# A change to a kernel

A Trainium2 kernel in raw Bass. Each change is traced through the code before it is run; then its result is given, and at the end why.

## The inputs

From the reference program:

~~~python
D_MODEL = 1024
BATCH = 1
SEQ = 512
DEPTH = 2
DEC_BATCH = 8
DEC_SEQ = 16
PAST_LEN = 1024
CHUNK = 64
N_META = 16
Q_BLOCK = 128
EPS = 1e-6
MLA_HEADS = 8
QK_NOPE = 64
QK_ROPE = 32
V_HEAD = 64
Q_LORA = 256
KV_LORA = 128
ROPE_THETA = 10000.0
HG_HEADS = 4
HG_DK = 128
HG_DV = 128
D_FF = 2816
CONV_W = 3
MLA_WIDTH = MLA_HEADS * V_HEAD
HG_KW = HG_HEADS * HG_DK
HG_WIDTH = HG_HEADS * HG_DV
MIX_WIDTH = MLA_WIDTH + HG_WIDTH
IN_WIDTH = Q_LORA + KV_LORA + QK_ROPE + 2 * HG_KW + 2 * HG_WIDTH
kernel_name = 'hymba_mla_hgrn2_convglu_stream_step'
_drawn_inputs = setup_inputs
def setup_inputs(seed: int = 0) -> dict:
    key = jax.random.key(seed)
    ks = jax.random.split(key, 26)
    f32 = jnp.float32
    def nrm(k, shape, scale=1.0):
        return jax.random.normal(k, shape, f32) * scale
    def gain(k, shape):
        return 1.0 + 0.05 * jax.random.normal(k, shape, f32)
    return {
        'x_prompt': nrm(ks[0], (BATCH, SEQ, D_MODEL)),
        'x_sample': nrm(ks[1], (DEC_BATCH, DEC_SEQ, D_MODEL)),
        'cache_kv_latent': nrm(ks[2], (DEPTH, DEC_BATCH, PAST_LEN, KV_LORA)),
        'cache_k_rope': nrm(ks[3], (DEPTH, DEC_BATCH, PAST_LEN, QK_ROPE)),
        'state_hgrn': nrm(ks[4], (DEPTH, DEC_BATCH, HG_HEADS, HG_DK, HG_DV), 0.5),
        'state_ffn_conv': nrm(ks[5], (DEPTH, DEC_BATCH, CONV_W - 1, D_FF)),
        'meta_tokens': nrm(ks[6], (N_META, D_MODEL)),
        'w_in': nrm(ks[7], (DEPTH, D_MODEL, IN_WIDTH), D_MODEL ** -0.5),
        'norm_mix_pre': gain(ks[8], (DEPTH, D_MODEL)),
        'norm_mix_post': gain(ks[9], (DEPTH, D_MODEL)),
        'q_norm': gain(ks[10], (DEPTH, Q_LORA)),
        'kv_norm': gain(ks[11], (DEPTH, KV_LORA)),
        'w_uq': nrm(ks[12], (DEPTH, Q_LORA, MLA_HEADS * (QK_NOPE + QK_ROPE)), Q_LORA ** -0.5),
        'w_uk': nrm(ks[13], (DEPTH, KV_LORA, MLA_HEADS, QK_NOPE), KV_LORA ** -0.5),
        'w_uv': nrm(ks[14], (DEPTH, KV_LORA, MLA_HEADS, V_HEAD), KV_LORA ** -0.5),
        'hg_lower_bounds': 1.0 + 0.1 * jax.random.normal(ks[15], (DEPTH, HG_KW), f32),
        'hg_out_norm': gain(ks[16], (DEPTH, HG_DV)),
        'w_out': nrm(ks[17], (DEPTH, MIX_WIDTH, D_MODEL), MIX_WIDTH ** -0.5),
        'norm_ffn_pre': gain(ks[18], (DEPTH, D_MODEL)),
        'norm_ffn_post': gain(ks[19], (DEPTH, D_MODEL)),
        'w_ffn_up': nrm(ks[20], (DEPTH, D_MODEL, 2 * D_FF), D_MODEL ** -0.5),
        'ffn_conv_w': nrm(ks[21], (DEPTH, CONV_W, D_FF), CONV_W ** -0.5),
        'ffn_conv_b': nrm(ks[22], (DEPTH, D_FF), 0.01),
        'w_ffn_down': nrm(ks[23], (DEPTH, D_FF, D_MODEL), D_FF ** -0.5),
        'final_norm': gain(ks[24], (D_MODEL,)),
    }
def setup_inputs(seed=0):
    import zlib
    import numpy as np
    out = dict(_drawn_inputs(seed))
    spreads = {}
    factors = {'q_norm': 4.356, 'ffn_conv_b': 6.862}
    for name, (base, spread) in spreads.items():
        noise = np.random.default_rng([zlib.crc32(name.encode()), seed]).standard_normal(out[name].shape)
        drawn = base * np.exp(spread * noise) if base else spread * noise
        out[name] = __import__('jax').numpy.asarray(drawn.astype(out[name].dtype))
    for name, factor in factors.items():
        out[name] = (out[name] * factor).astype(out[name].dtype)
    return out
~~~

## The kernel

This version passes the check below. Parts that the changes do not touch are left out, as marked.

~~~python
from contextlib import ExitStack
import numpy as np
import concourse.bass as bass
from concourse import mybir
F32 = mybir.dt.float32
F32R = mybir.dt.float32r
U8 = mybir.dt.uint8
BF16 = mybir.dt.bfloat16
ALU = mybir.AluOpType
ACT = mybir.ActivationFunctionType
AX_X = mybir.AxisListType.X
P = 128
D = 1024
KD = D // P
DEPTH = 2
META = 16
# ... lines 17 to 20 left out
T = PT + SAMP
# ... lines 22 to 25 left out
HM, NOPE, ROPE, VH = 8, 64, 32, 64
QL, KL = 256, 128
HG = 4
FF = 2816
KF = FF // P
FH = KF // 2
# ... lines 32 to 37 left out
W_PIECE = 1024
W_HALF = W_PIECE // 2
N_IN, N_UQ, N_OUT = 20, 2, KD
P_UQ = N_IN
P_OUT = P_UQ + N_UQ
# ... lines 43 to 49 stand in the diff
NS = KF - NPL
G4 = 4
# ... lines 52 to 59 stand in the diff
_u = _p = P_UP + 2 * NPL
# ... lines 61 to 67 stand in the diff
T_HG = 0
T_LAT = T_HG + 4 * HG
T_UQ = T_LAT + 4
Q_NOPE = {2: (0, 1), 3: (2, 3), 6: (6, 7), 7: (4, 5)}
T_UK = T_UQ + HM
T_OUT = T_UK + HM // 2
T_UP = T_OUT + KD
TILES = T_UP + 2 * NPL
C_MIXPRE, C_MIXPOST, C_FFNPRE, C_FFNPOST = 0, 8, 16, 24
C_QN, C_KVN, C_HGN, C_LB0, C_LB1, C_FIN, C_CB, C_CW = 32, 34, 35, 36, 40, 44, 52, 74
NCOL = C_CW + 3 * KF
def build(nc, a):
    ctx = ExitStack()
# ... lines 81 to 86 stand in the diff
                sems[name] = ctx.enter_context(nc.semaphore(name))
            return sems[name]
        X = sb(ctx, "X", [P, KD, T])
        Y = sb(ctx, "Y", [P, KD, T])
        Hh = sb(ctx, "Hh", [P, KD, T], F32R)
        Hl = sb(ctx, "Hl", [P, KD, T], F32R)
        wraw = sb(ctx, "wraw", [P, RAW, W_PIECE])
        whi = sb(ctx, "whi", [P, SPL, W_PIECE], F32R)
        wlo = sb(ctx, "wlo", [P, SPL, W_PIECE], F32R)
# ... lines 96 to 104 left out
        cols = sb(ctx, "cols", [P, DEPTH, NCOL])
        lbs = sb(ctx, "lbs", [P, DEPTH, 2, HG])
# ... lines 107 to 177 left out
        ff = ExitStack()
        gw = ExitStack()
        gh_f = sb(gw, "gh_f", [P, G4, T])
        gl_f = sb(gw, "gl_f", [P, G4, T])
        gw.close()
# ... lines 183 to 191 stand in the diff
        Sf = sb(sw, "Sf", [P, 3, KH, HALF])
        sw.close()
        Sl = sb(tk, "Sl", [P, 3, KH, HALF], F32R)
        tk.close()
        ex = ExitStack()
        whi_x = sb(ex, "whi_x", [P, W_PIECE], F32R)
        wlo_x = sb(ex, "wlo_x", [P, W_PIECE], F32R)
        ex.close()
        ff.close()
        def chunk_no(l, c):
            return l * NS + c - NPL
        def unit_of(j, i):
            return j // NS * UNITS_L + U_PROD[j % NS + NPL] + i
        def product_of(u):
            return next(((c, u - u0) for c, u0 in U_PROD.items() if u0 <= u < u0 + PRODUCTS), None)
        def piece_of(u):
# ... lines 208 to 225 stand in the diff
                    parts, at = [], 0
                    for f in range(8 * (p - p0), 8 * (p - p0) + 8):
                        n, c = f // (c1 - c0), c0 + f % (c1 - c0)
                        b = FH * n + c % FH
                        s, x = S_DOWN[c // FH] + b // 8, P * (b % 8)
                        if parts and parts[-1][0] == s and parts[-1][2] == x:
                            parts[-1] = (s, parts[-1][1], x + P, parts[-1][3])
                        else:
                            parts.append((s, x, x + P, at))
                        at += P
                    return parts
            return [(stored(p), 0, W_PIECE, 0)]
# ... lines 238 to 244 stand in the diff
            loaded[_g] = (f"w_in{_s}", _count[_s])
            earlier[_g] = _holds[_s]
            _holds[_s] = _g
        ring, users = {}, {}
        _at, _in = 0, [None] * (2 * SPL)
        for _g in range(DEPTH * UNITS_L):
            if _g % UNITS_L == UNITS_L - 1:
                ring[_g], users[_g] = None, [_g - UNITS_L + 1 + U_PROD[KF - 1] + T1]
                continue
            _w = 1 if product_of(_g % UNITS_L) else 2
            _at += _at % _w
            ring[_g] = _at % (2 * SPL)
            _slots = [(_at + i) % (2 * SPL) for i in range(_w)]
# ... lines 258 to 261 left out
        def unit_in(w, x, g):
            if ring[g] is None:
                return x[:, :]
            c = W_HALF * (ring[g] % 2)
            return w[:, ring[g] // 2, c:c + (W_HALF if product_of(g % UNITS_L) else W_PIECE)]
# ... lines 267 to 270 left out
        def pair_of(g):
            k = product_of(g % UNITS_L)
            return k is not None and k[1] in PAIRS and ring[g + 1] == ring[g] + 1 and \
                any(g % UNITS_L in v and g % UNITS_L + 1 in v for v in split_after.values())
        def pair_in(w, g):
            return w[:, :, :].rearrange("p s c -> p (s c)")[:, W_HALF * ring[g]:W_HALF * ring[g] + W_PIECE]\
# ... lines 277 to 310 stand in the diff
            return l * (KD + 3 * NS) + n + 1
        def dve_took(l, c):
            return l * (NS + (NQ - 2) * KD + 3) + c - NPL + 1 + (group_of(c) - 1) * KD
        def pb(name):
            return ctx.enter_context(nc.psum_tensor(name, [P, 1024], F32))
# ... lines 316 to 323 left out
        def halves(ps, n=HALF, p0=0, p1=P):
            return ps[p0:p1, :].rearrange("p (a n) -> p a n", a=2)[:, :, 0:n]
# ... lines 326 to 339 left out
        for n in range(DEPTH * N_NORM + 1):
# ... lines 341 to 343 left out
        def sums(n):
# ... lines 345 to 363 left out
        def down_added(l, q, n):
            return l * (NS + (NQ - 2) * KD + 3) + GROUPS[q][1] - NPL + (q - 1) * KD + n + 1
# ... lines 366 to 376 left out
        def product_no(l, c, i):
            return chunk_no(l, c) * PRODUCTS + i + 1
        def unit_end(g):
            l, u = divmod(g, UNITS_L)
            if product_of(u):
                return "product", product_no(l, *product_of(u))
            for q, u0 in U_PASS.items():
# ... lines 384 to 386 left out
            t = u if u < P_UQ else T_UQ + 4 * (u - P_UQ) + 3 if u < P_OUT else T_OUT + u - P_OUT if u < P_UP else \
                T_UP + u - P_UP
            return "tile", l * TILES + t + 1
        split_after = {}
        _i = P_UP + 2 * NPL - 1
        for _u in range(U_PROD[NPL], UNITS_L):
            _w, _k = max(users[UNITS_L + _u]) - UNITS_L, product_of(_u)
            if _k and product_of(_w):
                _w += LATE[_k[1]]
            _i = max(_i, _w)
            split_after.setdefault(_i, []).append(_u)
# ... lines 398 to 429 left out
        def xh_slot(i, k):
            return (sq[:, k % 2, :], wff[:, k % 2, 0:T])[i == 2 * DEPTH and k % 4 >= 2]
        def xh_uses_before(i, x, k):
            u, v = 2 * KD * i + KD * x + k, KD * x + k
            if i < 2 * DEPTH or v < 2:
# ... lines 435 to 440 left out
        def cols_of(x):
            return slice(HALF * x, HALF * x + HALF)
# ... lines 443 to 446 left out
        def _(sp):
            def x_in(x, k):
                sp.dma_start(X[:, k, cols_of(x)], a["xT"][k, :, cols_of(x)]).then_inc(S(x_in_at(x, k)[0]), 16)
            def latents(l, b):
                sp.wait_ge(S("s_scores"), l * DB + b - 1)
                sp.dma_start(ckT[:, b % 2, :], a["ckT"][l, b]).then_inc(S(f"ck_in{b % 2}"), 16)
                for x in range(2):
                    sp.dma_start(cpe[64 + 32 * x:96 + 32 * x, b % 2, 0:512], a["cpe"][l, b][:, 512 * x:512 * x + 512])\
                        .then_inc(S(f"ck_in{b % 2}"), 16)
            def turned_rows(half):
                for i in range(4):
                    sp.dma_start(Y[64:96, 4 * half + i, :], q_turned[32 * i:32 * i + 32, :]).then_inc(S("q_rope"), 16)
            def key_rows(lo, hi, name):
# ... lines 460 to 473 stand in the diff
                    latents(l, 2)
                    for b in range(2, DB):
                        if b + 1 < DB:
                            latents(l, b + 1)
                        if b == 2:
                            sp.wait_ge(S("oa"), HM * (l + 1))
                        else:
                            sp.wait_ge(S("s_oa"), l * DB + b - 2)
                        sp.dma_start(ctok(b), a["ctok"][l, b]).then_inc(ctok_in(l, b)[0], 16)
                l = g // PIECES
                if g % PIECES == P_OUT + 2:
                    sp.wait_ge(S("sst_out0"), 32 * (l + 1))
                    sp.dma_start(wB, a["wB"][l]).then_inc(S("wB_in"), 16)
                    sp.wait_ge(S("roped"), 2 * l + 1)
                    turned_rows(0)
                    sp.dma_start(Y[96:100, 0:4, :], a["qrows"][:, 0:4, :]).then_inc(S("rows_first"), 16)
                if g % PIECES == P_OUT + 3:
                    sp.wait_ge(S("dec"), HG * (l + 1))
                    sp.wait_ge(S("kpe"), l + 1)
                    key_rows(0, 2, "rows_first")
                    sp.wait_ge(S("o"), HG * (l + 1))
                    key_rows(2, HM, "rows_rest")
                    sp.dma_start(Y[96:100, 4:8, :], a["qrows"][:, 4:8, :]).then_inc(S("rows_rest"), 16)
                    sp.wait_ge(S("roped"), 2 * l + 2)
                    turned_rows(1)
                p = g % PIECES
                if earlier[g] is not None:
                    sp.wait_ge(S("w_split"), earlier[g] // PIECES * UNITS_L + last_unit(earlier[g] % PIECES) + 1)
                if p == P_CHUNK[NPL]:
# ... lines 503 to 513 stand in the diff
                        sp.dma_start(sin4[32 * i:32 * i + 32, :], a["rope"][96:P, :]).then_inc(S("sin_in"), 16)
                if g == 0:
                    x_in(0, 1)
                if g == 1:
                    sp.dma_start(ones[:, :], a["ones"]).then_inc(S("ones"), 16)
                    for k in (3, 5, 7):
                        x_in(0, k)
                if g == 2:
                    for k in (1, 3, 5, 7):
                        x_in(1, k)
                    for t_, name in ((ident, "ident"), (mask_f, "masks"), (reset_f, "reset"), (ind_f, "ind")):
                        sp.dma_start(t_[:, :] if len(t_.shape) == 2 else t_[:, :, :], a[name]).then_inc(S("const"), 16)
            def y_out(x, k):
                sp.wait_ge(S("y_out" if x else "y_scaled"), k + 1)
                sp.dma_start(a["o_y"][k, :, cols_of(x)], Y[:, k, cols_of(x)]).then_inc(S("out"), 16)
# ... lines 529 to 535 left out
        def _(pool):
# ... lines 537 to 545 left out
            def add_turned(l, half):
# ... lines 547 to 551 left out
                pool.tensor_tensor(q_turned, tmp[:, 0, :], tmp[:, 1, :], ALU.add).then_inc(S("roped"), 1)
            def split_out(l, heads):
                pool.wait_ge(S("tile"), l * TILES + T_UQ)
                for h in heads:
                    n = l * HG + h
                    pool.wait_ge(S("ob"), n + 1)
                    pool.tensor_tensor(Hh[:, 4 + h, :], ob[:, h, :], zero[:, 0:1].broadcast_to([P, T]), ALU.add)\
# ... lines 559 to 561 left out
            def normalize(l):
                for u in range(NU):
                    h, j = UNITS[u]
                    n = unit_keys(j)
                    pool.wait_ge(S("inv_sum"), l * NU + u + 1)
# ... lines 567 to 598 stand in the diff
                        add_turned(l, 1)
                    decay_state(l, h)
                pool.wait_ge(S("s0_decayed"), HG * (l + 1))
                pool.wait_ge(S("q_rope"), 128 * (l + 1))
                pool.wait_ge(S("kpe"), l + 1)
                for i in range(4):
                    x, r = i // 2, i % 2
                    if l or i:
                        pool.wait_ge(S("qpe"), 4 * l + i)
                    pool.tensor_copy((acc, R)[x][64 + 32 * r:96 + 32 * r, 0:512].rearrange("p (b h t) -> p h b t", h=HM, t=DT),
                                           Y[64:96, :, PT + 64 * x:PT + 64 * x + 64].rearrange("p h (b t) -> p h b t", t=DT))\
                        .then_inc(S("qpe"), 1)
# ... lines 611 to 624 stand in the diff
                return pe.matmul(out, lhsT, rhs, start=start, stop=stop, skip_group_check=True)
            def tr(out, in_):
                n = in_.shape[0]
                return pe.transpose(out, in_, ident[0:n, 0:n])
            def norm_sum(n, ps):
# ... lines 630 to 647 left out
            def tile_free(tt):
                last = tt - 1
                while last >= 0 and PS(last) is not PS(tt):
# ... lines 651 to 654 left out
                elif last >= 0 and (PS(tt) is G[0] or PS(tt) is G[1]):
                    pe.wait_ge(S(f"evac{last % 2}"), slot_use(last))
            def tile(tt, chunks, rh, rl, ready=None, part=None, after=None):
                lo, hi = part or (0, len(chunks))
                if lo == 0:
                    tile_free(tt)
                for i in range(lo, hi):
                    g, c, k = chunks[i]
                    pe.wait_ge(S("w_split"), g + 1)
                    if ready is not None:
# ... lines 665 to 667 left out
                    for x in range(2):
                        o = bank(PS(tt), x)
                        cs = slice(HALF * x, HALF * x + HALF)
# ... lines 671 to 675 left out
                    if after is not None:
                        after(k)
            def in_tile(l, i, part=None, ready=None, after=None):
                g = l * UNITS_L + i
                tile(l * TILES + i, [(g, k * P, k) for k in range(KD)], Hh, Hl, ready, part, after)
            def half_tile(tt, chunks, rh, rl, x, part, done):
                for i in range(*part):
                    g, c, k = chunks[i]
                    pe.wait_ge(S("w_split"), g + 1)
# ... lines 685 to 701 left out
            def first_two(tt, g, base, i, halves_free, second_free, third_free, between):
                def third(x, k):
                    if not k and third_free[x] is not None:
                        pe.wait_ge(S(third_free[x][0]), third_free[x][1])
                    half_tile(tt + 2, [(g + 2, c * P, c) for c in range(KD)], Hh, Hl, x, (k, k + 1), "tile" if x else None)
                for x in range(2):
                    if x and second_free is None:
# ... lines 709 to 714 left out
                    for k in range(KD):
# ... lines 716 to 723 left out
                        if halves_free is None:
# ... lines 725 to 730 left out
            def chunk(l, c):
                j, s, q = chunk_no(l, c), c % 2, group_of(c)
                x_, y_, z_ = bank(G[s], 0), bank(G[s], 1), bank(WA, s)
                lo, hi = slice(0, KH), slice(KH, KD)
                a_, b_ = cols_of(0), cols_of(1)
                def product(i, to, h, m, start):
                    g = unit_of(j, i)
                    pe.wait_ge(S("w_split"), g + 1)
                    wh, wl = w_hi_of(g), w_lo_of(g)
                    for k in range(KH):
                        ws = slice(k * P, k * P + P)
# ... lines 742 to 745 left out
                if c - 2 >= max(GROUPS[q][0], NPL):
                    pe.wait_ge(S("gl"), 2 * (l * KF + c - 2) + 1)
# ... lines 748 to 753 left out
                product(B11, x_, Hh[:, lo, a_], Hl[:, lo, a_], True)
                product(B21, y_, Hh[:, hi, a_], Hl[:, hi, a_], True)
                if c == NPL:
                    pe.wait_ge(S("s_dve"), s_split(l, 0))
                pe.wait_ge(S("act_took"), act_took(l, c, 0))
                product(T2, x_, Sh[:, 1, :, :], Sl[:, 1, :, :], False)
                if c == NPL:
# ... lines 761 to 763 left out
                product(T3, z_, Sh[:, 2, :, :], Sl[:, 2, :, :], True)
                if c == NPL:
                    pe.wait_ge(S("s_dve"), s_split(l, 2))
                pe.wait_ge(S("act_took"), act_took(l, c, 1))
                product(T1, x_, Sh[:, 0, :, :], Sl[:, 0, :, :], False)
                pe.wait_ge(S("act_took"), act_took(l, c, 2))
                product(T4, z_, Hh[:, hi, b_], Hl[:, hi, b_], False)
                if c == NPL:
                    pe.wait_ge(S("s_dve"), s_split(l, 3))
                pe.wait_ge(S("dve_took"), dve_took(l, c))
                product(B22, x_, Hh[:, lo, b_], Hl[:, lo, b_], False)
            def down_pass(l, q):
                c0, c1 = GROUPS[q]
                nk = c1 - c0
                def block(n, i, to, x):
                    f = nk * n + i
                    g = l * UNITS_L + U_PASS[q] + f // 8
                    ws = slice(P * (f % 8), P * (f % 8) + P)
                    pe.wait_ge(S("w_split"), g + 1)
                    if n == 0 and x == 0:
                        pe.wait_ge(S("gl"), 2 * (l * KF + c0 + i) + 2)
                    wh, wl, h, m = w_hi_of(g)[:, ws], w_lo_of(g)[:, ws], gh[:, (c0 + i) % G4, :], gl[:, (c0 + i) % G4, :]
# ... lines 786 to 799 left out
                for n in range(3):
# ... lines 801 to 805 left out
                    elif n != 1:
                        pe.wait_ge(S("gl"), 2 * (l * KF + c1 - 2 + n // 2) + 1)
# ... lines 808 to 839 left out
            def level(l, h, lv):
# ... lines 841 to 857 left out
                for j in range(4):
                    cs = slice(META + P * j, META + P * j + P)
                    if m == 32:
                        for p0 in (0, 64):
                            c0 = META + P * j + p0
                            e = mm(WA[p0:p0 + m, bank + w * j + p0 // 2:bank + w * j + p0 // 2 + m], zk[:, c0:c0 + m],
                                   zq[:, c0 + m:c0 + 2 * m])
# ... lines 865 to 869 left out
                if m <= 8:
                    c = bank + 256 if m else 0
                    mm(WA[:, c:c + w], zk[:, PT:T], later(slice(PT, T), w))
                    c, w = c + w, META // 2 if m else META
                    e = mm(WA[:, c:c + w], zk[:, 0:P], later(slice(0, META), w))
# ... lines 875 to 1204 left out
        def _(act):
# ... lines 1206 to 1267 left out
            def w_high(l, u):
# ... lines 1269 to 1274 left out
                to, of = by_kind(w_hi_of(g), u, True), by_kind(raw_unit(g), u, False)
# ... lines 1276 to 1293 left out
            for l in range(DEPTH):
# ... lines 1295 to 1328 left out
                def q_nope(i):
                    tt = t0 + T_UQ + i
                    act.wait_ge(S("tile"), tt + 1)
                    for h in Q_NOPE[i]:
                        p0 = NOPE * (h % 2)
# ... lines 1334 to 1578 left out
                def conv_first(c):
                    act.wait_ge(S("ax"), l * KF + c + 1)
# ... lines 1581 to 1585 left out
                def silu(c):
                    act.wait_ge(S("conv"), l * KF + c + 1)
# ... lines 1588 to 1592 left out
                def g_high(c):
                    act.wait_ge(S("gl"), 2 * (l * KF + c) + 1)
# ... lines 1595 to 1623 left out
                def chunk(c, pending):
# ... lines 1625 to 1632 left out
                    act.wait_ge(S("ax"), l * KF + c)
# ... lines 1634 to 1645 left out
                    act.wait_ge(S("gl"), 2 * (l * KF + c) - 1)
# ... lines 1647 to 1649 left out
                for q, (c0, c1) in enumerate(GROUPS):
                    for c in range(max(c0, NPL), c1):
                        chunk(c, c - 1 if c > max(c0, NPL) else None)
                    last_c, u0, nk = max(c1 - 1, NPL - 1), U_PASS[q], c1 - c0
# ... lines 1654 to 1661 left out
                    for n in range(KD):
# ... lines 1663 to 1665 left out
                        if not q and n == 3:
                            s_high(Sh[:, 0, :, :], Sf[:, 0, :, :], 18)
                            act.wait_ge(S("tile"), t0 + T_UP + 2 * NPL)
# ... lines 1669 to 1702 left out
                def rstd_end(x):
                    act.wait_ge(S("sqh_summed"), 4 * KD * DEPTH + KD * (x + 1))
# ... lines 1705 to 1780 left out
            act.wait_ge(S("out"), 16 * (2 * DEPTH + 2 * KD))
        @block.vector
        def _(dve):
# ... lines 1784 to 1810 left out
            def add_square(n, k, first):
                c = squares(n) + k
                dve.wait_ge(S("sq"), c + 1)
                if first:
                    if sums(n):
                        dve.wait_ge(S("ssum"), sums(n))
# ... lines 1817 to 1852 left out
            def w_low(l, u):
                g = l * UNITS_L + u
                if g < DEPTH * UNITS_L:
                    dve.wait_ge(S("w_hi"), g + 1)
                    to, hi_ = (by_kind(t, u, True) for t in (w_lo_of(g), w_hi_of(g)))
                    of = by_kind(raw_unit(g), u, False)
# ... lines 1859 to 1915 left out
            for l in range(DEPTH):
# ... lines 1917 to 1975 left out
                def take_nope(i):
                    tt = t0 + T_UQ + i
                    dve.wait_ge(S("tile"), tt + 1)
                    for h in Q_NOPE[i]:
                        p0 = NOPE * (h % 2)
# ... lines 1981 to 2107 left out
                def take_head(h):
                    dve.wait_ge(S("oa"), l * HM + h + 1)
                    o, rows = G[0][0:VH, 512:1024], slice(64 * (h % 2), 64 * (h % 2) + 64)
# ... lines 2111 to 2144 left out
                for par in range(2):
                    rows = slice(64 * par, 64 * par + 64)
# ... lines 2147 to 2151 left out
                for h in range(3, HM):
# ... lines 2153 to 2155 left out
                    if h == 3:
                        w_low(l, SPL + P_UQ + 1)
# ... lines 2158 to 2165 left out
                def sample_norm(b):
                    m = ms[:, b % 2, :]
                    dve.wait_ge(S("s_exp"), l * DB + b + 1)
                    step(tt_(m[:, 6:7], m[:, 4:5], m[:, 5:6], ALU.add))
# ... lines 2170 to 2186 left out
                for par in range(2):
                    rows = slice(64 * par, 64 * par + 64)
# ... lines 2189 to 2194 left out
                for n in range(KD - 3):
                    add_square(n0 + N_MIXPOST, n, n == 0)
                    w_low(l, SPL + P_OUT + n)
# ... lines 2198 to 2208 left out
                w_low(l, P_UP)
                w_low(l, P_UP + 1)
# ... lines 2211 to 2216 left out
                w_low(l, P_UP + 2)
# ... lines 2218 to 2237 left out
                w_low(l, P_UP + 3)
                dve.wait_ge(S("rstd"), n0 + N_FFNPRE + 1)
                step(fill(ax[:, :, 0:2], 0.0))
                def conv_rest(c):
                    dve.wait_ge(S("silu"), 2 * (l * KF + c) + 1)
                    n_ = EXT - 2
                    for i in (1, 2):
                        did(stt(cc[:, 0:n_], ax[:, c % 2, i:i + n_], col(l, C_CW + i * KF + c), cc[:, 0:n_], ALU.mult, ALU.add),
# ... lines 2246 to 2255 left out
                def plain_v(c):
                    tt = t0 + T_UP + 2 * c + 1
                    d = two(tmp[:, c % 2, :])
                    dve.wait_ge(S("silu"), 2 * (l * KF + c) + 2)
# ... lines 2260 to 2262 left out
                def g_low(c):
                    dve.wait_ge(S("gh"), l * KF + c + 1)
                    did(tt_(gl[:, c % G4, :], tmp[:, c % 2, :], gh[:, c % G4, :], ALU.subtract), "gl")
                def times_v(c):
                    d = tmp[:, c % 2, :]
                    dve.wait_ge(S("silu"), 2 * (l * KF + c) + 2)
                    if group_of(c) == NQ - 1:
                        step(tt_(d, d, R[:, :], ALU.mult))
                    dve.wait_ge(S("product"), product_no(l, c, B22))
# ... lines 2272 to 2279 left out
                def s_sum(to, k, x, minus, plus=False):
                    did(stt(to, X[:, k, cols_of(x)], col(l, C_FFNPRE + k), minus, ALU.mult, ALU.add if plus else ALU.subtract),
# ... lines 2282 to 2284 left out
                w_low(l, P_UP + 4)
# ... lines 2286 to 2290 left out
                w_low(l, P_UP + 5)
                conv_rest(1)
                g_low(0)
# ... lines 2294 to 2297 left out
                w_low(l, P_UP + 6)
                g_low(1)
                conv_rest(2)
                plain_v(2)
                w_low(l, P_UP + 7)
# ... lines 2303 to 2306 left out
                def chunk(c, pending):
                    u0, s = U_PROD[c], c % 2
# ... lines 2309 to 2312 left out
                    if pending is not None:
                        conv_rest(pending)
                    lows(l, u0 + B11)
                    after(B21)
                    dve.wait_ge(S("act_took"), act_took(l, c, 0))
                    step(tt_(s_[:, 2:2 + HALF], bank(G[s], 1), p1, ALU.add))
                    step(tt_(s_[:, 2:2 + HALF], s_[:, 2:2 + HALF], R[:, cols_of(0)], ALU.mult))
                    if pending is not None:
                        times_v(pending)
                    lows(l, u0 + T2)
                    if pending is not None:
                        g_low(pending)
                    after(T1)
                    dve.wait_ge(S("act_took"), act_took(l, c, 2))
                    did(tt_(p7[:, :], p7[:, :], bank(G[s], 0), ALU.add), "dve_took")
                    lows(l, u0 + T1)
                    after(T4)
                    step(tt_(u2, u2, bank(WA, s), ALU.add))
# ... lines 2331 to 2333 left out
                for q, (c0, c1) in enumerate(GROUPS):
                    for c in range(max(c0, NPL), c1):
                        chunk(c, c - 1 if c > max(c0, NPL) else None)
                    last_c, u0, nk = max(c1 - 1, NPL - 1), U_PASS[q], c1 - c0
                    lows(l, u0 - 2)
                    if q:
                        conv_rest(last_c)
                        lows(l, u0 - 1)
# ... lines 2342 to 2347 stand in the diff
                        for x in range(2):
                            s_low(3 + x, Hl[:, 2 * x:2 * x + 2, cols_of(1)], s4_part(x),
# ... lines 2350 to 2356 stand in the diff
                            if q == 1:
                                dve.wait_ge(S("act_took"), down_copied(l, n))
                            y = Y[:, n, :]
                            did(tt_(two(y), two(y), halves(down_bank(n)), ALU.add), "dve_took")
                            if q == NQ - 2:
# ... lines 2362 to 2368 left out
                for n in range(3, KD):
                    dve.wait_ge(S("half_a"), AH * l + n + 1)
                    did(tt_(Y[:, n, cols_of(0)], Y[:, n, cols_of(0)], bank(half_bank(n, 0), 0), ALU.add), "y2")
# ... lines 2372 to 2374 left out
                def ffn_out_b(n):
                    dve.wait_ge(S("down"), down_no(l, NQ - 1, n))
                    did(tt_(Y[:, n, cols_of(1)], Y[:, n, cols_of(1)], bank(half_bank(n, 1), 1), ALU.add), "y2")
# ... lines 2378 to 2381 left out
                if l + 1 == DEPTH:
# ... lines 2383 to 2458 left out
def layouts(x):
# ... lines 2460 to 2479 left out
    for l in range(DEPTH):
        up = x["w_ffn_up"][l]
        av = np.stack([up[:, :FF].reshape(D, KF, P), up[:, FF:].reshape(D, KF, P)], 2).reshape(D, 2 * FF)
        uq = blocks(x["w_uq"][l][:, uq_cols])
        parts = [blocks(x["w_in"][l][:, in_cols]),
                 uq.reshape(2, 4, P, 256).transpose(0, 2, 1, 3).reshape(2, P, W_PIECE),
                 blocks(x["w_out"][l])]
        for hf in range(2):
            parts.append(blocks(av[:, hf * 2 * FH * P:(hf + 1) * 2 * FH * P]))
            dn = x["w_ffn_down"][l][hf * FH * P:(hf + 1) * FH * P].reshape(FH, P, KD, P)
            parts.append(dn.transpose(2, 0, 1, 3).reshape(FH, 8, P, P).transpose(0, 2, 1, 3).reshape(FH, P, W_PIECE))
        stream.append(np.concatenate(parts, 0))
    ins["wstream"] = np.stack(stream)
    ins["wA"] = np.concatenate([x["w_uk"].reshape(DEPTH, KL, 512), x["w_uv"].reshape(DEPTH, KL, 512)], 2)
    ins["wB"] = x["w_uk"].transpose(0, 3, 2, 1).reshape(DEPTH, NOPE, 1024)
    ins["ckT"] = x["cache_kv_latent"].transpose(0, 1, 3, 2)
    ins["cpe"] = x["cache_k_rope"].transpose(0, 1, 3, 2)
    ins["ctok"] = x["cache_kv_latent"].reshape(DEPTH, DB, PC, P, KL).transpose(0, 1, 3, 2, 4).reshape(DEPTH, DB, P, PAST)
    ins["s0"] = x["state_hgrn"].transpose(0, 2, 3, 1, 4).reshape(DEPTH, HG, P, DB * P)
    ins["cst"] = x["state_ffn_conv"].transpose(0, 3, 1, 2).reshape(DEPTH, KF, P, DB * 2).transpose(0, 2, 1, 3)\
        .reshape(DEPTH, P, KF * DB * 2)
# ... lines 2501 to 2503 left out
    pack = np.concatenate([
# ... lines 2505 to 2507 left out
        both(x["final_norm"].reshape(KD, P)), col(x["ffn_conv_b"]), x["ffn_conv_w"].reshape(DEPTH, CONV * KF, P)], 1)
# ... lines 2509 to 2530 left out
    return {n: np.ascontiguousarray(v) for n, v in ins.items()}
CONV = 3
OUTS = {
    "o_y": (KD, P, T), "o_kv": (DEPTH, P, T), "o_kpe": (DEPTH, ROPE, T), "o_pst": (DEPTH, HG, P, P),
    "o_sst": (DEPTH, HG, P, DB * P), "o_conv": (DEPTH, P, KF, 2 + DB * 2),
}
def kernel(**inputs):
    import concourse.bacc as bacc
    from concourse.bass_utils import run_bass_kernel_spmd
    arrays = {"in_" + n: v for n, v in layouts({k: np.asarray(v) for k, v in inputs.items()}).items()}
    nc = bacc.Bacc("TRN2", target_bir_lowering=False, num_devices=1)
    aps = {n[3:]: nc.dram_tensor(n, v.shape, mybir.dt.from_np(v.dtype), kind="ExternalInput").ap() for n, v in arrays.items()}
    for n, shape in OUTS.items():
        aps[n] = nc.dram_tensor(n, shape, F32, kind="ExternalOutput").ap()
# ... lines 2545 to 2548 left out
    conv = conv.transpose(0, 2, 1, 3).reshape(DEPTH, FF, 2 + DB * 2)
    sst = r["o_sst"].reshape(DEPTH, HG, P, DB, P).transpose(0, 3, 1, 2, 4)
    def rows(v):
        v = v.transpose(0, 2, 1)
        return v[:, None, :PT], v[:, PT:].reshape(DEPTH, DB, DT, -1)
    (pkv, skv), (ppe, spe) = rows(kv), rows(kpe)
    out = (y[:, META:PT].T[None], y[:, PT:].T.reshape(DB, DT, D), pkv, ppe, r["o_pst"][:, None],
           conv[:, :, :2].transpose(0, 2, 1)[:, None], skv, spe, sst,
           conv[:, :, 2:].reshape(DEPTH, FF, DB, 2).transpose(0, 2, 3, 1))
    return tuple(np.ascontiguousarray(o) for o in out)
~~~

## The check

Each version is built for the chip and then run in the instruction-level simulator with its race detector on. The run must end, and the outputs must be finite and agree with the reference within bounds. A version can fail by a data race, a semaphore race, a deadlock, NaN or inf, wrong values, a read of memory that it has not written, or a refusal by the build. The simulator fills memory that was never written with NaN and refuses most reads of bytes that still belong to an earlier tile.

## Change 1, to the kernel above

~~~diff
--- before.py
+++ after.py
@@ -43,7 +43,7 @@
 P_UP = P_OUT + N_OUT
 S_UP = [P_UP, P_UP + 2 * FH + FH]
 S_DOWN = [s + 2 * FH for s in S_UP]
-RAW, SPL = 2, 3
+RAW, SPL, SLOTS = 2, 3, 5
 NPL = 3
 GROUPS = [(0, 2), (2, 6), (6, 10), (10, 14), (14, 18), (18, KF)]
 NQ = len(GROUPS)
@@ -52,8 +52,11 @@
 KH = KD // 2
 PRODUCTS = 7
 B11, B21, T2, T3, T1, T4, B22 = range(PRODUCTS)
-LATE = {B11: 1, B21: 0, T2: 1, T3: 0, T1: 0, T4: 1, B22: 0}
-PAIRS = (B11, T2, T4)
+LATE = {B11: 1, B21: 0, T2: 1, T3: 0, T1: 1, T4: 0, B22: 0}
+PAIRS = (B11, T2, T1)
+CHUNK_PIECES = 4
+BATCHES = [(NPL, 7), (7, FH), (FH, 14), (14, 18), (18, KF)]
+EARLY = 2
 def group_of(c):
     return next(q for q, (c0, c1) in enumerate(GROUPS) if c0 <= c < c1)
 U_PROD, U_PASS, P_CHUNK, P_PASS = {}, {}, {}, {}
@@ -61,7 +64,7 @@
 for _q, (_c0, _c1) in enumerate(GROUPS):
     for _c in range(max(_c0, NPL), _c1):
         U_PROD[_c], P_CHUNK[_c] = _u, _p
-        _u, _p = _u + PRODUCTS, _p + 2
+        _u, _p = _u + PRODUCTS, _p + CHUNK_PIECES
     U_PASS[_q], P_PASS[_q] = _u, _p
     _u, _p = _u + _c1 - _c0, _p + _c1 - _c0
 UNITS_L, PIECES = _u, _p
@@ -81,6 +84,7 @@
     sems = {}
     def sb(stack, name, shape, dt=F32):
         return stack.enter_context(nc.sbuf_tensor(name, shape, dt))
+    wsum = nc.dram_tensor("wsum", [DEPTH, NS, P, 2 * W_PIECE], F32, kind="Internal").ap()
     with ctx:
         def S(name):
             if name not in sems:
@@ -183,9 +187,7 @@
         gh = sb(ff, "gh", [P, G4, T], F32R)
         gl = sb(ff, "gl", [P, G4, T], F32R)
         cout = sb(ff, "cout", [P, KF, 2 + DB * 2])
-        wff = sb(ff, "wff", [P, 2, W_PIECE])
-        t23 = sb(ff, "t23", [P, 3, W_HALF])
-        t2, t3 = t23[:, 0:2, :], t23[:, 2, :]
+        wff = sb(ff, "wff", [P, SLOTS - RAW, W_PIECE])
         tk = ExitStack()
         Sh = sb(tk, "Sh", [P, 3, KH, HALF], F32R)
         sw = ExitStack()
@@ -208,18 +210,21 @@
             q = next((q for q, u0 in U_PASS.items() if u0 <= u < u0 + GROUPS[q][1] - GROUPS[q][0]), None)
             return u if q is None else P_PASS[q] + u - U_PASS[q]
         def raw_slot(p):
-            return p % 2 if p < P_UP + 2 * NPL else p % 4
+            return p % RAW if p < P_UP + 2 * NPL else (p - P_UP) % SLOTS
         def raw_of(p):
-            return wraw[:, p % 2, :] if raw_slot(p) < 2 else wff[:, p % 2, :]
+            s = raw_slot(p)
+            return wraw[:, s, :] if s < RAW else wff[:, s - RAW, :]
         def last_unit(p):
             for c, p0 in P_CHUNK.items():
-                if p0 <= p < p0 + 2:
-                    return U_PROD[c] + (T4, B22)[p - p0]
+                if p0 <= p < p0 + CHUNK_PIECES:
+                    return U_PROD[c] + (B21, T3, T4, B22)[p - p0]
             return next((U_PASS[q] + p - p0 for q, p0 in P_PASS.items() if p0 <= p < p0 + GROUPS[q][1] - GROUPS[q][0]), p)
         def parts_of(p):
             for c, p0 in P_CHUNK.items():
-                if p0 <= p < p0 + 2:
-                    return [(S_UP[c // FH] + 2 * (c % FH) + p - p0, 0, W_PIECE, 0)]
+                if p0 <= p < p0 + CHUNK_PIECES:
+                    s = S_UP[c // FH] + 2 * (c % FH)
+                    return [[(s, 0, W_PIECE, 0)], [(None, 0, W_PIECE, 0)], [(None, W_PIECE, 2 * W_PIECE, 0)],
+                            [(s + 1, W_HALF, W_PIECE, 0)]][p - p0]
             for q, p0 in P_PASS.items():
                 c0, c1 = GROUPS[q]
                 if p0 <= p < p0 + c1 - c0:
@@ -238,7 +243,7 @@
         def stored(p):
             return p + 4 if p < T_LAT else p - T_LAT if p < N_IN else p
         loaded, earlier = {}, {}
-        _count, _holds = [0] * 4, [None] * 4
+        _count, _holds = [0] * SLOTS, [None] * SLOTS
         for _g in range(DEPTH * PIECES):
             _s = raw_slot(_g % PIECES)
             _count[_s] += 16 * len(parts_of(_g % PIECES))
@@ -277,34 +282,22 @@
                 .rearrange("p (a c) -> p a c", a=2)
         def raw_pair(g):
             c, i = product_of(g % UNITS_L)
-            j = chunk_no(g // UNITS_L, c)
-            if i == B11:
-                return raw_of(P_CHUNK[c]).rearrange("p (a c) -> p a c", a=2)
-            if i == T2:
-                return t23[:, 0:3:2, :] if j % 2 == 0 else t23[:, 1:3, :]
-            return (wraw if raw_slot(P_CHUNK[c]) < 2 else wff)[:, :, W_HALF:W_PIECE]
+            return raw_of(P_CHUNK[c] + i // 2).rearrange("p (a c) -> p a c", a=2)
         def raw_unit(g):
             u = g % UNITS_L
             if not product_of(u):
                 return raw_of(piece_of(u))
             c, i = product_of(u)
-            j = chunk_no(g // UNITS_L, c)
-            a, v = raw_of(P_CHUNK[c]), raw_of(P_CHUNK[c] + 1)
-            return {B11: a[:, 0:W_HALF], B21: a[:, W_HALF:W_PIECE], T2: t2[:, j % 2, :], T3: t3[:, :],
-                    T1: v[:, 0:W_HALF], T4: a[:, W_HALF:W_PIECE], B22: v[:, W_HALF:W_PIECE]}[i]
+            return raw_of(P_CHUNK[c] + i // 2)[:, W_HALF * (i % 2):W_HALF * (i % 2) + W_HALF]
         def raw_ready(g):
             l, u = divmod(g, UNITS_L)
             if not product_of(u):
                 return loaded[l * PIECES + piece_of(u)]
             c, i = product_of(u)
-            if i in (B11, B21):
-                return loaded[l * PIECES + P_CHUNK[c]]
-            if i == B22:
-                return loaded[l * PIECES + P_CHUNK[c] + 1]
-            return summed(l, c, i)
-        def summed(l, c, i):
-            j = chunk_no(l, c)
-            return ("T3", 16 * (j + 1)) if i == T3 else ("T", 16 * (3 * j + {T1: 1, T2: 2, T4: 3}[i]))
+            return loaded[l * PIECES + P_CHUNK[c] + i // 2]
+        def summing(l, b):
+            n = l * len(BATCHES) + b
+            return f"sums{n % 3}", 112 * (n // 3)
         def act_took(l, c, i):
             return l * (KD + 3 * NS) + KD + 3 * (c - NPL) + i + 1
         def down_copied(l, n):
@@ -460,14 +453,6 @@
                 sp.dma_start(KT[64:96, lo:hi, :], kpe[64:96, 0:PT].rearrange("p (a n) -> p a n", a=1)
                              .broadcast_to([ROPE, hi - lo, PT])).then_inc(S(name), 16)
                 sp.dma_start(KT[96:100, lo:hi, :], a["krows"][:, lo:hi, :]).then_inc(S(name), 16)
-            def sum_parts(l, c):
-                j, b22 = chunk_no(l, c), a["wstream"][l, S_UP[c // FH] + 2 * (c % FH) + 1][:, W_HALF:W_PIECE]
-                if j >= 2:
-                    sp.wait_ge(S("w_split"), unit_of(j - 2, T4) + 1)
-                sp.dma_start(t2[:, j % 2, :], b22).then_inc(S(f"t2_in{j % 2}"), 16)
-                if j:
-                    sp.wait_ge(S("w_split"), unit_of(j - 1, T3) + 1)
-                sp.dma_start(t3[:, :], b22).then_inc(S("t3_in"), 16)
             for g in range(DEPTH * PIECES):
                 if g % PIECES == P_OUT + 5:
                     l = g // PIECES
@@ -503,11 +488,14 @@
                     sp.wait_ge(S("oas_taken"), l + 1)
                     sp.wait_ge(S("ob_split"), HG * (l + 1))
                     sp.wait_ge(S("out"), 32 * (l + 1))
-                for s, lo, hi, at in parts_of(p):
-                    sp.dma_start(raw_of(p)[:, at:at + hi - lo], a["wstream"][l, s][:, lo:hi]).then_inc(S(loaded[g][0]), 16)
                 for c, p0 in P_CHUNK.items():
                     if p == p0 + 1:
-                        sum_parts(l, c)
+                        name, n = summing(l, next(b for b, (c0, c1) in enumerate(BATCHES) if c0 <= c < c1))
+                        sp.wait_ge(S(name), n + 112)
+                for s, lo, hi, at in parts_of(p):
+                    of = a["wstream"][l, s] if s is not None else \
+                        wsum[l, next(c for c, p0 in P_CHUNK.items() if p0 <= p < p0 + CHUNK_PIECES) - NPL]
+                    sp.dma_start(raw_of(p)[:, at:at + hi - lo], of[:, lo:hi]).then_inc(S(loaded[g][0]), 16)
                 if g % PIECES == 6:
                     for i in range(4):
                         sp.dma_start(cos4[32 * i:32 * i + 32, :], a["rope"][64:96, :]).then_inc(S("cos_in"), 16)
@@ -567,32 +555,44 @@
                     pp = Pp(h, j)
                     pool.tensor_tensor(pp, pp, mx[:, 4 * (h % 2) + j, 2:3].broadcast_to([P, n]), ALU.mult)\
                         .then_inc(S("probs"), 1)
-            def sum_wait(l, c, i):
-                pool.wait_ge(S(summed(l, c, i)[0]), summed(l, c, i)[1])
-            def sum_t1(l, c):
-                v = raw_of(P_CHUNK[c] + 1)
-                name, n = loaded[l * PIECES + P_CHUNK[c] + 1]
-                pool.wait_ge(S(name), n)
-                if c > NPL:
-                    sum_wait(l, c - 1, T4)
-                pool.dma_start(v[:, 0:W_HALF], a["wstream"][l, S_UP[c // FH] + 2 * (c % FH)][:, 0:W_HALF],
-                               accum_op=ALU.add).then_inc(S("T"), 16)
-            def sum_t2(l, c):
-                j, v = chunk_no(l, c), raw_of(P_CHUNK[c] + 1)
-                pool.wait_ge(S(f"t2_in{j % 2}"), 16 * (j // 2 + 1))
-                sum_wait(l, c, T1)
-                pool.dma_start(t2[:, j % 2, :], v[:, 0:W_HALF], accum_op=ALU.add).then_inc(S("T"), 16)
-            def sum_t3(l, c):
-                j = chunk_no(l, c)
-                pool.wait_ge(S("t3_in"), 16 * (j + 1))
-                pool.dma_start(t3[:, :], a["wstream"][l, S_UP[c // FH] + 2 * (c % FH) + 1][:, 0:W_HALF],
-                               accum_op=ALU.add).then_inc(S("T3"), 16)
-            def sum_t4(l, c):
-                j, w = chunk_no(l, c), raw_of(P_CHUNK[c])
-                pool.wait_ge(S("w_split"), unit_of(j, B21) + 1)
-                sum_wait(l, c, T2)
-                pool.dma_start(w[:, W_HALF:W_PIECE], t2[:, j % 2, :], accum_op=ALU.add).then_inc(S("T"), 16)
+            def stored_parts(l, b):
+                c0, c1 = BATCHES[b]
+                s, n = S_UP[c0 // FH] + 2 * (c0 % FH), c1 - c0
+                return a["wstream"][l, s:s + 2 * n - 1:2], a["wstream"][l, s + 1:s + 2 * n:2], wsum[l, c0 - NPL:c1 - NPL]
+            left, right = slice(0, W_HALF), slice(W_HALF, W_PIECE)
+            to_t2, to_t3, to_t1, to_t4 = (slice(W_HALF * i, W_HALF * i + W_HALF) for i in range(4))
+            def start_sums(l, b):
+                (u, v, t), (name, n) = stored_parts(l, b), summing(l, b)
+                if n:
+                    pool.wait_ge(S(name), n)
+                pool.dma_start(t[:, :, W_PIECE:2 * W_PIECE], u).then_inc(S(name), 16)
+                pool.dma_start(t[:, :, to_t2], v[:, :, right]).then_inc(S(name), 16)
+                pool.dma_start(t[:, :, to_t3], v[:, :, left]).then_inc(S(name), 16)
+            def sum_t1_t3(l, b):
+                (u, v, t), (name, n) = stored_parts(l, b), summing(l, b)
+                pool.wait_ge(S(name), n + 48)
+                pool.dma_start(t[:, :, to_t1], v[:, :, left], accum_op=ALU.add).then_inc(S(name), 16)
+                pool.dma_start(t[:, :, to_t3], v[:, :, right], accum_op=ALU.add).then_inc(S(name), 16)
+            def sum_t2(l, b):
+                t, (name, n) = stored_parts(l, b)[2], summing(l, b)
+                pool.wait_ge(S(name), n + 80)
+                pool.dma_start(t[:, :, to_t2], t[:, :, to_t1], accum_op=ALU.add).then_inc(S(name), 16)
+            def sum_t4(l, b):
+                t, (name, n) = stored_parts(l, b)[2], summing(l, b)
+                pool.wait_ge(S(name), n + 96)
+                pool.dma_start(t[:, :, to_t4], t[:, :, to_t2], accum_op=ALU.add).then_inc(S(name), 16)
+            def weight_sums(l, b0, b1):
+                for b in range(b0, b1):
+                    start_sums(l, b)
+                for b in range(b0, b1):
+                    sum_t1_t3(l, b)
+                for b in range(b0, b1):
+                    sum_t2(l, b)
+                for b in range(b0, b1):
+                    sum_t4(l, b)
+            pool.wait_ge(S("tile"), 4)
             for l in range(DEPTH):
+                weight_sums(l, 0, EARLY)
                 for h in range(HG):
                     if h + 1 == HG:
                         add_turned(l, 0)
@@ -611,14 +611,7 @@
                 pool.wait_ge(S("qpe"), 4 * l + 4)
                 normalize(l)
                 split_out(l, range(HG))
-                sum_t1(l, NPL)
-                sum_t2(l, NPL)
-                for c in range(NPL, KF):
-                    sum_t3(l, c)
-                    sum_t4(l, c)
-                    if c + 1 < KF:
-                        sum_t1(l, c + 1)
-                        sum_t2(l, c + 1)
+                weight_sums(l, EARLY, len(BATCHES))
         @block.tensor
         def _(pe):
             def mm(out, lhsT, rhs, start=True, stop=True):
@@ -2342,6 +2335,7 @@
                         times_v(last_c)
                     else:
                         lows(l, u0 - 1)
+                        g_low(last_c)
                         for k in range(KH):
                             s_sum(Sf[:, 0, k, :], KH + k, 1, Sf[:, 0, k, :])
                         s_low(2, Sl[:, 0, :, :], Sf[:, 0, :, :], Sh[:, 0, :, :])
@@ -2350,7 +2344,8 @@
                                   Hh[:, 2 * x:2 * x + 2, cols_of(1)], -1.0)
                     if q == NQ - 1:
                         did(mark(), "R_used")
-                    g_low(last_c)
+                    if q:
+                        g_low(last_c)
                     for n in range(KD if q < NQ - 1 else 3):
                         if q:
                             dve.wait_ge(S("down"), down_no(l, q, n))
~~~

### Trace

1. The hunks, in order.
 - Constants: `SLOTS = 5`, new `LATE` and `PAIRS`, `CHUNK_PIECES = 4`, `BATCHES`, `EARLY`.
 - DRAM tensor `wsum` [2, 19, 128, 2048].
 - SBUF: `wff` has 3 slots; `t23` is gone.
 - `raw_slot`, `raw_of`, `last_unit` and `parts_of` use four pieces per chunk; `_count` and `_holds` have 5 entries.
 - `raw_pair`, `raw_unit` and `raw_ready` become uniform; `summing` names `sums0..2`.
 - SP drops `sum_parts` and its `t2_in`/`t3_in`, waits on `sums*`, and loads from `wsum`.
 - Pool runs batched DRAM accumulations after `tile` >= 4.
 - Vector: `g_low(last_c)` moves earlier for q = 0.

2. Does `wsum` hold the sums that the products need? The old code gave T1 = u.left + v.left, T2 = v.right + T1, T3 = v.left + v.right and T4 = u.right + T2. The new columns are T2 0:512, T3 512:1024, T1 1024:1536, T4 1536:2048. `start_sums` writes u into 1024:2048, v.right into T2 and v.left into T3. The accumulates add v.left to T1, v.right to T3, T1 to T2 and T2 to T4. All four values agree.

3. Do the pieces match the units? `i // 2` and `i % 2` give B11/B21 in piece 0, T2/T3 in piece 1, T1/T4 in piece 2 and B22 at the left of piece 3. `parts_of` loads u whole, wsum 0:1024, wsum 1024:2048, and v 512:1024 at offset 0. `last_unit` gives B21, T3, T4, B22, the last reader of each. The three `PAIRS` are contiguous inside one piece.

4. Batch slices: FH = 11, so the batches are (3,7), (7,11), (11,14), (14,18), (18,22), none crossing a half. Batch 0 has s = P_UP + 6 and n = 4: u takes s, s+2, s+4, s+6, and v the next one each. Batch 2 starts at `S_UP[1]` with n = 3. The last ends at `S_UP[1] + 21`. The shapes [n, 128, 512 or 1024] agree with `t`.

5. Are the accumulates ordered? The Trainium skill (DMA: Bandwidth & Descriptors) warns that an accumulate reads its destination and writes it later, and says to wait for the earlier DMA's semaphore. The three starts add 48, waited in full before T1 and T3. T1 and T3 run together on disjoint columns and reach 80, waited before T2; T4 waits 96; the total is 112. Every threshold is the sum of all DMAs issued so far on that semaphore, so no partial count can meet it.

6. Reuse of `sums*`. Layer 0: batches 0 and 1 use sums0 and sums1 from 0; batches 2, 3, 4 use sums2 from 0, sums0 from 112 and sums1 from 112. Layer 1: n = 5, 6 use sums2 from 112 and sums0 from 224; n = 7, 8, 9 use sums1 from 224, sums2 from 224 and sums0 from 336. The Pool waits for the base before it starts a batch, and a group of three has three names. SP waits for base + 112 before piece p0+1, and p0+2 follows that wait in its program. `wsum` is indexed by layer and chunk, so nothing is overwritten later. These operations close.

7. Can SP and Pool block each other? Batches 0 and 1 wait on `tile` >= 4 and their own DMAs. The first four tiles come before `T_LAT`; the Pool's loop opens with state decay for head 0, whose result is not printed as an input of those tiles. Batches 2 to 4 follow `normalize`, which needs attention, and `split_out`, which waits for `tile` and `ob`, and SP reaches chunk 11 far later. Layer 1's early batches need only their DMAs. No cycle appears in the printed lines.

8. Raw slots. P_UP = 30. Pieces below 36 use p % 2. Then 36 goes to slot 1, 37 to slot 2, 38 to 3, 39 to 4, 40 to 0. `_holds` carries the previous piece across the change of rule, and `loaded` counts each slot separately with 16 per part. Does 41 (slot 1) wait for 36? Yes, through `earlier`, as in every later trip.

9. First use of `wff`. Formerly slots 2 and 3 began at 38 = `P_CHUNK[NPL]`, where SP waits `oas_taken`, `ob_split` and `out`. Now piece 37 is in slot 2, `wff[:, 0, :]`, one piece before that guard, and in layer 0 `earlier[37]` is None. Is the load unordered with attention? Piece 36 replaces 35 in slot 1, so SP has already waited `w_split` >= 36. Vector reaches `w_low(l, P_UP + 5)` only after `rstd` for the FFN norm, which follows the mix output; that needs `Hh` from `split_out` and the sample heads. So the `ob_split` and `oas_taken` events are reached transitively. The `out` >= 32 event, two output DMAs of the layer, is not visibly implied. Whether their sources share bytes with `wff` slot 0 rests on left-out allocations. This stays an open risk, not a shown fault.

10. In layer 1, piece 37 also waits for the last layer 0 holder, and piece 36 waits for layer 1's unit 35. The same argument applies.

11. Split schedule. The ring has six half slots, so within a run of products unit i+6 overwrites unit i. New keys are B21, B21, T3, T3, T4, T4, B22. T1 and T4 share a key, so their replacements can form a pair. The T1 slot's replacement is the next chunk's T3, well after the current T4, so PE does not need it before the release. `split_after` is built from the same table. The body of `lows` is left out.

12. `g_low(2)` at q = 0 now precedes the `s_sum` loop and waits `gh`. `plain_v(2)` is already done; the order of `gl` increments does not change, and pass 0 reads only chunks 0 and 1. ACT's printed `s_high(Sh[:, 0...])` sits at n == 3, after left-out lines; no printed line has `g_high(2)` wait for that S part.

13. Space: `t23` frees 6144 bytes and `wff` gains 4096, so the stack shrinks. The final norm's use of `wff[:, k % 2, 0:T]` stays inside slots 0 and 1, after all splits.

14. The values, piece offsets, accumulation counts and semaphore reuse close. The riskiest new access is piece 37's DMA into `wff[:, 0, :]` ahead of the guard; `w_split` >= 36, waited at piece 36, closes most of it, with the output DMAs left open. The forecast is a pass, a data race there being the main alternative.

Verdict before the run: it passes the check (chance of passing: 64 in 100).

### Result

The version passed the check. It also gave the right result on a Trainium2 chip.

## Why change 1 passed

A near version failed with a semaphore race:

~~~text
SemaphoreRace: Pool (I-950) waits for semaphore $139 t_start >= 48, which can be met by Pool (I-943) (incremented it to 16), Pool (I-944) (incremented it to 32), Pool (I-945) (incremented it to 48) and also by Pool (I-946) (incremented it to 64), Pool (I-947) (incremented it to 80), Pool (I-948) (incremented it to 96): on hardware the wait may pass after either.
~~~

From that version to this one:

~~~diff
--- before.py
+++ after.py
@@ -296,6 +296,7 @@
             c, i = product_of(u)
             return loaded[l * PIECES + P_CHUNK[c] + i // 2]
-        def batch_no(l, c):
-            return l * len(BATCHES) + next(b for b, (c0, c1) in enumerate(BATCHES) if c0 <= c < c1)
+        def summing(l, b):
+            n = l * len(BATCHES) + b
+            return f"sums{n % 3}", 112 * (n // 3)
         def act_took(l, c, i):
             return l * (KD + 3 * NS) + KD + 3 * (c - NPL) + i + 1
@@ -490,6 +491,6 @@
                 for c, p0 in P_CHUNK.items():
                     if p == p0 + 1:
-                        sp.wait_ge(S("t4_sum"), 16 * (batch_no(l, c) + 1))
-                        sp.wait_ge(S("t13_sum"), 32 * (batch_no(l, c) + 1))
+                        name, n = summing(l, next(b for b, (c0, c1) in enumerate(BATCHES) if c0 <= c < c1))
+                        sp.wait_ge(S(name), n + 112)
                 for s, lo, hi, at in parts_of(p):
                     of = a["wstream"][l, s] if s is not None else \
@@ -562,21 +563,23 @@
             to_t2, to_t3, to_t1, to_t4 = (slice(W_HALF * i, W_HALF * i + W_HALF) for i in range(4))
             def start_sums(l, b):
-                u, v, t = stored_parts(l, b)
-                pool.dma_start(t[:, :, W_PIECE:2 * W_PIECE], u).then_inc(S("t_start"), 16)
-                pool.dma_start(t[:, :, to_t2], v[:, :, right]).then_inc(S("t_start"), 16)
-                pool.dma_start(t[:, :, to_t3], v[:, :, left]).then_inc(S("t_start"), 16)
+                (u, v, t), (name, n) = stored_parts(l, b), summing(l, b)
+                if n:
+                    pool.wait_ge(S(name), n)
+                pool.dma_start(t[:, :, W_PIECE:2 * W_PIECE], u).then_inc(S(name), 16)
+                pool.dma_start(t[:, :, to_t2], v[:, :, right]).then_inc(S(name), 16)
+                pool.dma_start(t[:, :, to_t3], v[:, :, left]).then_inc(S(name), 16)
             def sum_t1_t3(l, b):
-                u, v, t = stored_parts(l, b)
-                pool.wait_ge(S("t_start"), 48 * (l * len(BATCHES) + b + 1))
-                pool.dma_start(t[:, :, to_t1], v[:, :, left], accum_op=ALU.add).then_inc(S("t13_sum"), 16)
-                pool.dma_start(t[:, :, to_t3], v[:, :, right], accum_op=ALU.add).then_inc(S("t13_sum"), 16)
+                (u, v, t), (name, n) = stored_parts(l, b), summing(l, b)
+                pool.wait_ge(S(name), n + 48)
+                pool.dma_start(t[:, :, to_t1], v[:, :, left], accum_op=ALU.add).then_inc(S(name), 16)
+                pool.dma_start(t[:, :, to_t3], v[:, :, right], accum_op=ALU.add).then_inc(S(name), 16)
             def sum_t2(l, b):
-                t = stored_parts(l, b)[2]
-                pool.wait_ge(S("t13_sum"), 32 * (l * len(BATCHES) + b + 1))
-                pool.dma_start(t[:, :, to_t2], t[:, :, to_t1], accum_op=ALU.add).then_inc(S("t2_sum"), 16)
+                t, (name, n) = stored_parts(l, b)[2], summing(l, b)
+                pool.wait_ge(S(name), n + 80)
+                pool.dma_start(t[:, :, to_t2], t[:, :, to_t1], accum_op=ALU.add).then_inc(S(name), 16)
             def sum_t4(l, b):
-                t = stored_parts(l, b)[2]
-                pool.wait_ge(S("t2_sum"), 16 * (l * len(BATCHES) + b + 1))
-                pool.dma_start(t[:, :, to_t4], t[:, :, to_t2], accum_op=ALU.add).then_inc(S("t4_sum"), 16)
+                t, (name, n) = stored_parts(l, b)[2], summing(l, b)
+                pool.wait_ge(S(name), n + 96)
+                pool.dma_start(t[:, :, to_t4], t[:, :, to_t2], accum_op=ALU.add).then_inc(S(name), 16)
             def weight_sums(l, b0, b1):
                 for b in range(b0, b1):
~~~

The weak point is the Pool's wait before an accumulate into `wsum`. `weight_sums(l, 0, EARLY)` starts two batches before it waits, so six DMAs are in flight. The near version counted all six on `t_start` and waited for 48. The message says I-943 to I-945 (to 48) can meet that wait, and so can I-946 to I-948 (to 96), so batch 0's accumulate could read T1 or T3 before its own starting values had landed. The ids match the six `start_sums` DMAs in issue order.

The passing version takes the name from `f"sums{n % 3}"`. In layer 0, batches 0 and 1 count on `sums0` and `sums1`, and the later group 2, 3, 4 on `sums2`, `sums0`, `sums1`. A reused name is held by `if n: pool.wait_ge(S(name), n)`. Within a batch, the Pool's 48, 80 and 96 above the base each equal everything issued on that name so far. SP's `n + 112` is the batch's full total, and a later batch adds to the name only after the Pool has waited for that total, so no partial or foreign count meets any of them.

The rule comes from the message and from the Trainium skill (DMA: Bandwidth & Descriptors), which asks for one semaphore per in-flight slot: engines finish independently, and a later DMA's increments can fill an earlier one's count. `t13_sum`, `t2_sum` and `t4_sum` shared counts in the same way; whether they would be reported alone is not run.

The trace in hindsight. The forecast was right. Steps 5 and 6 decided it: full-total thresholds 48, 80, 96 and 112, three names for at most three batches in flight, and a wait for the base on reuse. Recounted, they hold, layer 1's bases of 112 and 224 early and 224, 224, 336 late included. Step 11 is false in its keys: `_w += LATE[_k[1]]` takes the kind of the incoming unit, not of the unit that it overwrites. Between adjacent chunks with six half slots, the next B11 and B21 are released at T2, the next T2 and T3 at T1, the next T1 and T4 at B22, and the next B22 at the next B11. So the pairs are the incoming B11/B21, T2/T3 and T1/T4; the replacements of T1 and T4 are the next T3 and T1, which are no pair. The error did not change the forecast. Step 9 left piece 37's load into `wff[:, 0, :]` ahead of the `out` wait as a doubt; the race detector reported nothing there, which settles it for the simulator, and the chip run gave the right result without proving the order. Steps 7, 9, 11 and 12 leaned partly on left-out lines: the body of `lows`, allocations, and the inputs of early tiles.

To carry over. When several batches of DMAs are started before the first is waited for, check that every increment on a semaphore that a wait does not count is ordered after that wait or after the increments that it counts; a semaphore used again by a later batch meets this when it is first waited up to its old total.
